# A change to a kernel

A Trainium2 kernel in raw Bass. Each change is traced through the code before it is run; then its result is given, and at the end why.

## The inputs

From the reference program:

~~~python
D_MODEL = 1024
BATCH = 1
SEQ = 512
DEPTH = 2
GRID_W = 64
CTX_LEN = 256
HEAD_DIM = 64
N_MIXERS = 4
GROUP_HEADS = D_MODEL // (N_MIXERS * HEAD_DIM)
GROUP_WIDTH = GROUP_HEADS * HEAD_DIM
KV_HEADS = GROUP_HEADS // 2
KV_WIDTH = KV_HEADS * HEAD_DIM
Q_BLOCK = 128
WINDOW = 128
ROPE_THETA = 10000.0
GLA_DK = HEAD_DIM // 2
GLA_KW = GROUP_HEADS * GLA_DK
GLA_GATE_RANK = 16
GLA_GATE_TAU = 16.0
GLA_CHUNK = 64
MLSTM_CHUNK = 64
D_FF = 4 * D_MODEL
N_MOD = 6
EPS = 1e-6
NEG = -1e30
IN_SPLITS = (GROUP_WIDTH, KV_WIDTH, KV_WIDTH,
             GROUP_WIDTH, KV_WIDTH, KV_WIDTH,
             GLA_KW, GLA_KW, GROUP_WIDTH, GROUP_WIDTH, 2 * GLA_GATE_RANK,
             GROUP_WIDTH, GROUP_WIDTH, GROUP_WIDTH, GROUP_WIDTH,
             2 * GROUP_HEADS, 2 * GROUP_HEADS)
IN_WIDTH = sum(IN_SPLITS)
kernel_name = 'hybrid_parallel_heads_dit_block'
_drawn_inputs = setup_inputs
def setup_inputs(seed: int = 0) -> dict:
    key = jax.random.key(seed)
    ks = jax.random.split(key, 24)
    f32 = jnp.float32
    nrm = lambda k, shape, s: jax.random.normal(k, shape, f32) * s
    D = D_MODEL
    return {
        'x': nrm(ks[0], (BATCH, SEQ, D), 1.0),
        'c': nrm(ks[1], (BATCH, D), 1.0),
        'ctx': nrm(ks[2], (BATCH, CTX_LEN, D), 1.0),
        'c_ctx': nrm(ks[3], (D,), 1.0),
        'w_mod': nrm(ks[4], (DEPTH, D, N_MOD * D), 0.5 * D ** -0.5),
        'b_mod': nrm(ks[5], (DEPTH, N_MOD * D), 0.02),
        'g_norm1': 1.0 + nrm(ks[6], (DEPTH, D), 0.02),
        'g_norm2': 1.0 + nrm(ks[7], (DEPTH, D), 0.02),
        'w_in': nrm(ks[8], (DEPTH, D, IN_WIDTH), D ** -0.5),
        'g_q_a': 1.0 + nrm(ks[9], (DEPTH, HEAD_DIM), 0.02),
        'g_k_a': 1.0 + nrm(ks[10], (DEPTH, HEAD_DIM), 0.02),
        'g_q_b': 1.0 + nrm(ks[11], (DEPTH, HEAD_DIM), 0.02),
        'g_k_b': 1.0 + nrm(ks[12], (DEPTH, HEAD_DIM), 0.02),
        'sink_b': nrm(ks[13], (DEPTH, GROUP_HEADS), 0.5),
        'w_gla_gate': nrm(ks[14], (DEPTH, 2, GLA_GATE_RANK, GLA_KW), GLA_GATE_RANK ** -0.5),
        'b_gla_gate': nrm(ks[15], (DEPTH, 2, GLA_KW), 0.1),
        'g_gla_out': 1.0 + nrm(ks[16], (DEPTH, HEAD_DIM), 0.02),
        'b_mlstm_i': nrm(ks[17], (DEPTH, 2, GROUP_HEADS), 0.1),
        'b_mlstm_f': 3.0 + nrm(ks[18], (DEPTH, 2, GROUP_HEADS), 0.5),
        'g_mlstm_out': 1.0 + nrm(ks[19], (DEPTH, HEAD_DIM), 0.02),
        'w_out': nrm(ks[20], (DEPTH, D, D), D ** -0.5),
        'w_mlp1': nrm(ks[21], (DEPTH, D, D_FF), D ** -0.5),
        'w_mlp2': nrm(ks[22], (DEPTH, D_FF, D), D_FF ** -0.5),
    }
def setup_inputs(seed=0):
    import zlib
    import numpy as np
    out = dict(_drawn_inputs(seed))
    spreads = {}
    factors = {'g_norm1': 6.718,
     'g_norm2': 4.381,
     'g_q_a': 8.0,
     'g_k_a': 8.0,
     'g_q_b': 8.0,
     'g_k_b': 8.0,
     'sink_b': 8.0,
     'b_gla_gate': 8.0,
     'g_gla_out': 8.0,
     'b_mlstm_i': 64.0,
     'g_mlstm_out': 64.0}
    for name, (base, spread) in spreads.items():
        noise = np.random.default_rng([zlib.crc32(name.encode()), seed]).standard_normal(out[name].shape)
        drawn = base * np.exp(spread * noise) if base else spread * noise
        out[name] = __import__('jax').numpy.asarray(drawn.astype(out[name].dtype))
    for name, factor in factors.items():
        out[name] = (out[name] * factor).astype(out[name].dtype)
    return out
~~~

## The kernel

This version passes the check below. Parts that the changes do not touch are left out, as marked.

~~~python
import numpy as np
import concourse.bass as bass
from concourse import mybir
F32 = mybir.dt.float32
F32R = mybir.dt.float32r
BF16 = mybir.dt.bfloat16
U8 = mybir.dt.uint8
ALU = mybir.AluOpType
ACT = mybir.ActivationFunctionType
AX_X = mybir.AxisListType.X
P = 128
D_MODEL = 1024
SEQ = 512
CTX = 256
T = SEQ + CTX
DEPTH = 2
GRID_W = 64
HD = 64
KD = D_MODEL // P
TILES = T // P
LAT_TILES = SEQ // P
GLA_DK = 32
GATE_RANK = 16
GLA_TAU = 16.0
# ... lines 25 to 32 left out
QUARTERS = 4
# ... lines 34 to 44 left out
Q_ROWS = 8
M_ROWS = Q_ROWS * (QUARTERS - 1)
ROW_SLOTS = (0, 2, 4, 5)
ROW_AT = (4, 8, 17, 21, 25, 29, 33, 37)
ROWS = M_ROWS + len(ROW_AT)
# ... lines 50 to 99 left out
    def add(self, k=1):
        self.n += k
        return self.at(0)
# ... lines 103 to 113 left out
def build(nc, x_in, ctx_in, w_big, w_mod, vecs, consts, gla_gate, rows, out):
# ... lines 115 to 124 left out
    xT = keep("xT", [KD, T])
# ... lines 126 to 143 left out
    gs = keep("gs", [KD, 2])
# ... lines 145 to 171 left out
    TB = T * 4
    RH = cur[0]
    RS = RH + KD * TB
    RU = RS + KD * TB
    RV = RU + 16 * TB
    END = RV + 6 * 260 * 4 + 6 * 256 * 4 + 6 * 512 * 4
    assert END <= nc.sbuf_usable_end, (END, nc.sbuf_usable_end)
    h_hi = place("h_hi", RH, [KD, T], F32R)
# ... lines 180 to 185 left out
    first_mod = [place(f"first_mod{j}", a, [KD, WC]) for j, a in enumerate(first_at)]
# ... lines 187 to 193 left out
    tmp = [place(f"tmp{i}", RV + i * TB, [T]) for i in range(8)]
# ... lines 195 to 209 left out
    HALF = T // 2
    OPB = 4 * HALF * 4
    op_at = (RU + KD * TB, RU + KD * TB + 2 * OPB, RV + OPB)
    op_hi = [place(f"op_hi{r}", a, [4, HALF], F32R) for r, a in enumerate(op_at)]
    op_lo = [place(f"op_lo{r}", a + OPB, [4, HALF], F32R) for r, a in enumerate(op_at)]
    op_t = [place(f"op_t{r}", a + OPB, [4, HALF]) for r, a in enumerate(op_at)]
    t2b = place("t2b", RV, [4, HALF])
    row_cm = place("row_cm", RV + 3 * OPB, [D_MODEL])
    x_add = place("x_add", RH, [2, 2, HALF])
    sqt = [hid[:, 2 * i:2 * i + 2, HALF:T] for i in range(2)]
    sqa = [hid[:, 2 * i:2 * i + 2, 0:HALF] for i in range(2)]
# ... lines 221 to 232 left out
    op_hi1 = [place(f"op_hi1{r}", a, [4, HALF1], F32R) for r, a in enumerate(op1_at)]
    op_lo1 = [place(f"op_lo1{r}", a + OPB1, [4, HALF1], F32R) for r, a in enumerate(op1_at)]
    op_t1 = [place(f"op_t1{r}", a + OPB1, [4, HALF1]) for r, a in enumerate(op1_at)]
# ... lines 236 to 286 left out
    op_cache = nc.dram_tensor("op_cache", (7, 2, P, 4 * HALF), F32).ap()
# ... lines 288 to 295 left out
    def sem(name):
        if name not in S:
            S[name] = nc.alloc_semaphore(name)
        return S[name]
    def tile_landed(name):
        return sem(f"tile_landed{('11', '12', '21', '22').index(name)}")
    def cols(j, n=1):
        return slice(j * P, (j + n) * P)
# ... lines 304 to 448 left out
    with blk:
        @blk.sync
        def _(sp):
# ... lines 452 to 463 left out
                mods.add()
            def load_w(idx, w):
                if w == PROJ:
                    sp.wait_ge(sem("mw_lo"), 2 * PHASES * (QUARTERS - 1) + 24)
                elif w == PROJ + 2:
                    sp.wait_ge(sem("big_done"), slot_done(PROJ - 1) + 2 * PHASES * QUARTERS - 2)
                elif w == PROJ + 3:
                    sp.wait_ge(sem("lo_ready"), w - 1)
                elif w > 0:
                    sp.wait_ge(sem("lo_ready"), w)
                sp.dma_start(raw_of(w)[:], idx).then_inc(landed(w)[0], 16)
                wts.add()
            def load_row(i):
                if i > M_ROWS:
                    sp.wait_ge(sem("row_done"), i)
                at = i % 2 * D_MODEL
                sp.dma_start(row_w, w_mod[MODS_1 + i // 2][:, at:at + D_MODEL]).then_inc(sem("row_landed"), 16)
            def load_block(name, i, part):
                b = ("11", "12", "21", "22").index(name)
                n = PROJ + part * BLOCKS + b
                if isinstance(i, int):
                    src = wslot(n + 2 * BLOCKS * i)
                else:
                    src = w_big[bass.ds(i[0] * (2 * BLOCKS) + n + 2 * BLOCKS * i[1], 1)].rearrange(
                        "o p (k m) -> p (o k) m", k=KD)
                sp.dma_start(mlp_raw[name][:], src).then_inc(tile_landed(name), 16)
            def wslot(n):
                return w_big[n].rearrange("p (k m) -> p k m", k=KD)
            def mslot(n):
                return w_mod[n].rearrange("p (k m) -> p k m", k=KD)
            load_w(wslot(0), 0)
            for i in range(FIRST_MODS // 2):
                for j in (i, FIRST_MODS // 2 + i):
                    sp.dma_start(first_mod[j][:], mslot(j)).then_inc(slot_landed(j), 16)
            load_mod(mslot(FIRST_MODS))
            load_w(wslot(1), 1)
            sp.wait_ge(sem("x_trans"), TILES)
            sp.dma_start(mod_b[:], mslot(FIRST_MODS + 1)).then_inc(sem(f"tile_landed{TILES - 1}"), 16)
            mods.add()
            sp.dma_start(cload[:], consts[:, C_KEEP:C_ALL]).then_inc(sem("masks_landed"), 16)
            sp.wait_ge(sem("cs_ready"), 1)
            sp.dma_start(cs_row.rearrange("o (k p) -> p (o k)", p=P), cs[:, :, 0],
                         allow_slow_non_contiguous=True).then_inc(sem("row_landed"), 16)
            for l in range(DEPTH):
                sp.dma_start(rowc[:], rows[l:l + 1, :].to_broadcast([P, rows.shape[1]])).then_inc(sem("lay_landed"), 16)
                sp.dma_start(wg[:], gla_gate[l]).then_inc(sem("lay_landed"), 16)
                w0, d0 = l * PROJ, l * LAYER_SLOTS
                for s in range(IN_SLOTS):
# ... lines 512 to 524 stand in the diff
                                     xT[:, ks, :]).then_inc(sem("x_kept"), 16)
                if l == 0:
                    load_mod(mslot(out_mod(l, 0)))
                sp.wait_ge(sem("qk_ready"), 6 * (l + 1))
                sp.wait_ge(sem("x_kept"), 16 * KEEP_PARTS * (l + 1))
                sp.wait_ge(sem("trb_done"), sum(len(key_span(m, j)[1]) > 2 for i in range(l) for m, j, _ in att_pairs(i)) + 1)
                sp.dma_start(xT[:], x_keep.rearrange("p (k t) -> p k t", k=KD)).then_inc(sem("x_back"), 16)
                load_w(wslot(d0 + IN_SLOTS + 2), w0 + IN_SLOTS + 2)
                if l == 0:
                    load_mod(mslot(out_mod(l, 1)))
                load_w(wslot(d0 + IN_SLOTS + 3), w0 + IN_SLOTS + 3)
                if l == DEPTH - 1:
                    def load1(name, n, q):
                        sp.dma_start(mlp_raw1[name][:], wslot(d0 + PROJ + 2 * BLOCKS * q + n)).then_inc(tile_landed(name), 16)
                    def block1(name, q):
                        load1(name, ("11", "12", "21", "22").index(name), q)
                    def op_store1(P_):
                        sp.wait_ge(sem("op_lo"), OP1 + 4 + P_)
                        for x, t in enumerate((op_hi1, op_lo1)):
                            sp.dma_start(op_cache1[P_, x].rearrange("p (k t) -> p k t", k=4),
                                         t[P_ % 3][:].bitcast(F32)).then_inc(slot_landed(P_ % 3), 16)
                    def op_load1(P_, q, q_before, P_before):
                        sp.wait_ge(sem("big_done"), big1(q_before, P_before, 1))
                        for x, t in enumerate((op_hi1, op_lo1)):
                            sp.dma_start(t[P_ % 3][:].bitcast(F32),
                                         op_cache1[P_, x].rearrange("p (k t) -> p k t", k=4)).then_inc(slot_landed(P_ % 3), 16)
                    sp.wait_ge(sem("row_done"), ROWS)
                    block1("11", 0)
                    sp.wait_ge(sem("big_done"), slot_done(w0 + IN_SLOTS))
                    block1("21", 0)
                    block1("22", 0)
                    sp.wait_ge(sem("lo_ready"), 2 * PROJ)
                    block1("12", 0)
                    for q in range(QUARTERS):
                        def operand1(P_):
                            if q == 0:
                                op_store1(P_)
                            elif P_ >= 3:
                                op_load1(P_, q, q, P_ - 3)
                        more = q + 1 < QUARTERS
                        for P_ in range(4):
                            operand1(P_)
                        operand1(4)
                        sp.wait_ge(sem("mw_lo"), lo1(q, 2, 1))
                        load1("21", BLOCKS, q)
                        operand1(5)
                        if q > 0:
                            operand1(6)
                        sp.wait_ge(sem("mw_lo"), lo1(q, 4, 1))
# ... lines 574 to 582 left out
                        if more:
                            op_load1(2, q + 1, q, 5)
                            op_load1(0, q + 1, q, 6)
                            for s, name in enumerate(B_TILES):
# ... lines 587 to 609 left out
                def mlp_loads(i, off, first, last):
# ... lines 611 to 618 left out
                    def op_store(P_):
                        sp.wait_ge(sem("op_lo"), 4 + P_)
                        for x, t in enumerate((op_hi, op_lo)):
                            sp.dma_start(op_cache[P_, x].rearrange("p (k t) -> p k t", k=4),
                                         t[buf(P_)][:].bitcast(F32)).then_inc(slot_landed(buf(P_)), 16)
                    def op_load(P_, ahead=0):
                        sp.wait_ge(sem("big_done"), bigs.at(2 * op_user_before(P_) + 2 + 2 * PHASES * ahead))
                        for x, t in enumerate((op_hi, op_lo)):
# ... lines 627 to 700 left out
                load_row(M_ROWS)
# ... lines 702 to 709 left out
        def _(gp):
            def low(n, r, src=raw[0]):
                gp.wait_ge(sem("hi_ready"), n)
                for x in range(LOW_PARTS):
                    ks = slice(x * KD // LOW_PARTS, (x + 1) * KD // LOW_PARTS)
# ... lines 715 to 722 left out
            def T_(name):
                return c.setdefault(name, Tally())
# ... lines 725 to 825 left out
        def _(act):
# ... lines 827 to 829 left out
            def T_(name):
                return c.setdefault(name, Tally())
# ... lines 832 to 851 left out
            nc.scalar.activation(cs[:, :, 0], vcol[0][:, V_C:V_C + KD], ACT.Exp, scale=-1.0)
            nc.scalar.activation(cs[:, :, 1], vcol[0][:, V_CC:V_CC + KD], ACT.Exp,
                                 scale=-1.0).then_inc(sem("c_exp"), 1)
            for j in range(TILES):
# ... lines 856 to 860 left out
                nc.scalar.activation(xT[:, :, cols(j)], pair(j).rearrange("p (k t) -> p k t", k=KD),
                                     ACT.Copy).then_inc(sem("x_in"), 1)
            def square(k, n_t, x_total):
# ... lines 864 to 866 left out
                nc.scalar.activation(tmp[k % 2][:, 0:n_t], xT[:, k, 0:n_t], ACT.Square).then_inc(sem("sq_ready"), 1)
                if k == KD - 1:
                    T_("acc").add(KD - 2)
            def rstd(at, src):
                act.wait_ge(sem("ms_ready"), T_("ms").add())
                step(nc.scalar.activation(tmp[3][:, at], src, ACT.Ln, bias=eps[:, 0:1], scale=1.0 / D_MODEL))
                nc.scalar.activation(tmp[3][:, at], tmp[3][:, at], ACT.Exp, scale=-0.5).then_inc(sem("rstd_ready"), 1)
            def norm_mlp(l, n_t, high_w, high_second, keep_first):
                h_mlp, op_hi = h_mlps[l], op_his[l]
                sh = modt[l][:].rearrange("p (m c) -> p m c", c=2)
                act.wait_ge(sem("ms_ready"), T_("ms").add())
                h = n_t // 2
                for th in range(2):
                    at = slice(th * h, (th + 1) * h)
                    step(nc.scalar.activation(tmp[3][:, at], bank(4, th * h, h), ACT.Ln, bias=eps[:, 0:1],
                                              scale=1.0 / D_MODEL))
                    nc.scalar.activation(tmp[3][:, at], tmp[3][:, at], ACT.Exp,
                                         scale=-0.5).then_inc(sem("rstd_ready"), 1)
                f0 = T_("hm").n
                def modulated(th, k):
                    act.wait_ge(sem("t_ready"), T_("t").add())
                    if (th, k) == (0, 0):
                        for c_i, a, b in x_spans(l, th):
                            ins = nc.scalar.activation(op_hi[0][:, 0, a:b], h_mlp[:, 0, a:b], ACT.Identity,
                                                       bias=sh[:, 24, c_i:c_i + 1], scale=gs[:, 0, c_i:c_i + 1])
                        ins.then_inc(sem("op_hi"), 1)
                    for c_i, a, b in x_spans(l, th):
                        ins = nc.scalar.activation(h_mlp[:, k, a:b], h_mlp[:, k, a:b], ACT.Identity,
                                                   bias=sh[:, 24 + k, c_i:c_i + 1], scale=gs[:, k, c_i:c_i + 1])
                    ins.then_inc(sem("h_mlp"), 1)
                def high(k):
                    act.wait_ge(sem("h_mlp"), f0 + k + 1)
                    ins = nc.scalar.activation(op_hi[k // 4][:, k % 4, 0:h], h_mlp[:, k, 0:h], ACT.Copy)
                    if k < 4 or k == KD - 1:
                        ins.then_inc(sem("op_hi"), 1)
                for k in range(KD + 1):
                    if k < KD:
                        modulated(0, k)
                    if k >= 2:
                        high(k - 1)
                    if k == 4:
                        high_w(1, 0)
                high_w(1, 1)
                T_("hm").add(2 * KD)
                for k in range(KD):
                    modulated(1, k)
                    if k == 3:
                        high_w(2, 0)
                        if l == 1:
                            high_second()
                        high_w(2, 1)
                        keep_first(0)
                        keep_first(1)
                    elif k == 4 and l == 0:
                        high_second()
            def keep_sum(n, to, src):
                act.wait_ge(sem("big_done"), n)
                nc.scalar.activation(to, src, ACT.Copy).then_inc(sem("kept"), 1)
            def norm(l, which, n_t, x_total, split=None):
                parts = [(0, 0, SEQ)] + ([(1, SEQ, T)] if n_t == T else [])
                hn = T_("h")
                t_n, hh_n = T_("t"), T_("h_hi")
                if l == 1 and which == 1:
                    rstd(slice(0, HALF), bank(4, 0, HALF))
                else:
                    rstd(slice(0, n_t), bank(4, 0, n_t))
                if split is not None:
                    split_hi(split)
# ... lines 935 to 945 stand in the diff
                        hh_n.add()
                    for c_i, a, b in parts:
                        ins = nc.scalar.activation(tmp[4 + k % 2][:, a:b], tmp[k % 2][:, a:b], ACT.Identity,
                                                   bias=sh[:, m0 + k, c_i:c_i + 1], scale=gs[:, k, c_i:c_i + 1])
                    ins.then_inc(sem("h_full"), 1)
                    if k > 0:
                        act.wait_ge(sem("h_full"), hh_n.add())
                        nc.scalar.activation(h_hi[:, k, 0:n_t], tmp[4 + k % 2][:, 0:n_t],
# ... lines 954 to 960 stand in the diff
                step(nc.scalar.activation(ms, ms, ACT.Ln, bias=eps[:, 0:1], scale=1.0 / HD))
                return nc.scalar.activation(ms, ms, ACT.Exp, scale=-0.5)
            def sigmoid(l, which, e, src):
                step(nc.scalar.activation(e, src, ACT.Exp, scale=-1.0))
                step(nc.scalar.activation(e, e, ACT.Ln, bias=1.0))
                nc.scalar.activation(e, e, ACT.Exp, scale=-1.0).then_inc(sem("sigmoid_ready"), 1)
            def gla_step(l, q):
                n = n_q(l)
                def level_exp(li):
                    level_exp_q(li)
                    level_exp_k(li)
                def level_exp_q(li):
                    b = li % 2
                    act.wait_ge(sem("eq_raw"), 7 * l + li)
                    nc.scalar.activation(eqk[b][:, 0, 0:n], eqk[b][:, 0, 0:n], ACT.Exp,
                                         scale=1.0 / GLA_TAU).then_inc(sem("eq_ready"), 1)
                def level_exp_k(li):
                    b = li % 2
                    act.wait_ge(sem("ek_raw"), 7 * l + li)
                    nc.scalar.activation(eqk[b][:, 1, 0:n], eqk[b][:, 1, 0:n], ACT.Exp,
                                         scale=1.0 / GLA_TAU).then_inc(sem("ek_ready"), 1)
                def own_pairs(hf):
                    j0, nt = halves(l)[hf]
                    act.wait_ge(sem("x_kept"), 16 * KEEP_PARTS * (l + 1))
                    act.wait_ge(sem("lev_done"), 16 * l + hf + 1)
                    nc.scalar.activation(sacc[:, :, j0 * P:(j0 + nt) * P], heads_of(nt), ACT.Copy,
                                         scale=2.0).then_inc(sem("lev_copied"), 1)
                def widest(hf):
                    j0, nt = halves(l)[hf]
                    act.wait_ge(sem("lev_copied"), 4 * l + hf + 1)
                    act.wait_ge(sem("lev_done"), 16 * l + 2 + hf + 1)
                    for a in range(2):
                        r = slice(64 * a, 64 * a + 64)
                        t0 = 64 - 64 * a
                        dst = sacc[r, :, j0 * P:(j0 + nt) * P].rearrange("p h (t c) -> p h t c", c=P)
                        src = heads_of(nt)[r].rearrange("p h (t c) -> p h t c", c=P)
                        ins = nc.scalar.activation(dst[:, :, :, t0:t0 + 64], src[:, :, :, t0:t0 + 64], ACT.Copy)
                    ins.then_inc(sem("lev_copied"), 1)
                x = q - LEVELS_AT
                if q == 5:
                    act.wait_ge(sem("absf_ready"), l + 1)
                    step(nc.scalar.activation(lsf[64:128, :], lsf[64:128, :], ACT.Exp))
                    nc.scalar.activation(lsf[64:128, :], lsf[64:128, :], ACT.Ln,
                                         bias=1.0).then_inc(sem("softplusf_ready"), 1)
                elif q in (8, 9):
                    d = q - 8
                    act.wait_ge(sem("pre_done"), 2 * l + d + 1)
                    nc.scalar.activation(pre[d][:], bank(pre_bank(l, d), 0, T), ACT.Identity, bias=lvec(l, LV_BG + d),
                                         scale=1.0).then_inc(sem("pre_ready"), 1)
                elif q == 10:
# ... lines 1011 to 1013 left out
                    for d in range(2):
                        nc.scalar.activation(ls[d][:], ls[d][:], ACT.Ln, bias=1.0).then_inc(sem("softplus_ready"), 1)
# ... lines 1016 to 1020 left out
                elif q == 14:
                    act.wait_ge(sem("ex_raw"), l + 1)
                    nc.scalar.activation(ex[:], ex[:], ACT.Exp, scale=1.0 / GLA_TAU).then_inc(sem("ex_ready"), 1)
                    nc.scalar.activation(dex[:], dex[:], ACT.Exp, scale=1.0 / GLA_TAU).then_inc(sem("ex_ready"), 1)
# ... lines 1025 to 1042 left out
                elif x == 12:
                    for d in range(2):
                        nc.scalar.activation(bb[d][:, 0:n], bb[d][:, 0:n], ACT.Exp,
                                             scale=1.0 / GLA_TAU).then_inc(sem("bexp_ready"), 1)
# ... lines 1047 to 1076 left out
            def roots(l, i):
                n = prep_n(l, i)
                act.wait_ge(sem("msab_ready"), 6 * l + i + 1)
                nc.scalar.activation(rab[i % RABS][:, 0:n], bank(4, 0, n), ACT.Ln, bias=eps[:, 0:1],
                                     scale=1.0 / HD).then_inc(sem("lnab_done"), 1)
                act.wait_ge(sem("lnab_done"), 6 * l + i + 1)
                nc.scalar.activation(rab[i % RABS][:, 0:n], rab[i % RABS][:, 0:n], ACT.Exp,
                                     scale=-0.5).then_inc(sem("rab_ready"), 1)
# ... lines 1085 to 1088 left out
            def mod_out(i):
                act.wait_ge(sem("mod_used"), FIRST_MODS + 1 + i)
                for m in range(2):
                    at = 2 * (FIRST_MODS + i) + m
                    ins = nc.scalar.activation(modall[:, 2 * at:2 * at + 2], bank(6, 2 * m, 2), ACT.Identity,
                                               bias=lvec(0, LV_BMOD + at), scale=1.0)
                ins.then_inc(sem("mod_out"), 1)
            def probs(l, u, hb, a0, b0):
# ... lines 1097 to 1100 left out
                nc.scalar.activation(prob_of(u)[:, hb, 0:T - lo], bank(2 * hb, lo, T - lo), ACT.Exp,
                                     bias=nb[:, u % 2, hb:hb + 1], scale=1.0,
                                     accum_out=psum_e[:, jp, 2 * p + hb:2 * p + hb + 1]).then_inc(sem("exp_done"), 1)
            def in_proj(l):
                scale = {6: GLA_DK ** -0.5, 10: HD ** -0.5, 11: HD ** -0.5}
                pending = None
                for s in range(IN_SLOTS):
                    for m in range(2):
# ... lines 1109 to 1118 left out
                        if (s, m) in FEAT_OF:
# ... lines 1120 to 1122 left out
                            if f == 12:
                                ins = nc.scalar.activation(ft[f][:], pair(g, 0, T), ACT.Identity,
                                                           bias=lvec(l, LV_GB), scale=1.0)
                            else:
                                ins = nc.scalar.activation(ft[f][:, 0:n], pair(g, 0, n), ACT.Copy,
                                                           scale=scale.get(f, 1.0))
# ... lines 1129 to 1135 left out
            def attention(l):
# ... lines 1137 to 1156 left out
                for u, (m, j, p) in enumerate(pairs):
# ... lines 1158 to 1162 left out
                    if m == 1:
                        for hb in range(2):
                            h = p + 2 * hb
                            ins = nc.scalar.activation(es[:, u // 2 % 2, 2 * p + hb:2 * p + hb + 1], rowc[:, h:h + 1], ACT.Exp,
                                                       bias=nb[:, u % 2, hb:hb + 1], scale=1.0)
# ... lines 1168 to 1170 left out
                    if GATE_U <= u < GATE_U + 3:
                        half = ro[:, 0:n_q(l) // P, 256:512]
                        if u == GATE_U:
                            act.wait_ge(sem("vt_ready"), 10 * (l + 1))
                            half_sig = nc.scalar.activation(half, half, ACT.Exp, scale=-1.0)
                        elif u == GATE_U + 1:
                            half_sig = nc.scalar.activation(half, half, ACT.Ln, bias=1.0)
                        else:
                            half_sig = nc.scalar.activation(half, half, ACT.Exp, scale=-1.0)
# ... lines 1180 to 1186 left out
            def mlstm(l):
# ... lines 1188 to 1192 left out
                def decays(s):
                    for d in range(2):
# ... lines 1195 to 1198 left out
                        for h in range(4):
                            ins = nc.scalar.activation(wb[s % 2][:, d, h, :], bank(d, h * P, P), ACT.Exp,
                                                       bias=col[:, j, 0, d, h:h + 1], scale=-1.0)
                        ins.then_inc(sem("w_ready"), 1)
                def weigh_inter(s):
                    for d in range(2):
# ... lines 1205 to 1208 left out
                        for h in range(4):
                            ins = nc.scalar.activation(t1[:, d, h, :], bank(6 + h % 2, (2 * d + h // 2) * 65, 65), ACT.Copy,
                                                       scale=col[:, j, 1, d, h:h + 1])
# ... lines 1212 to 1223 left out
            def finish(l):
# ... lines 1225 to 1235 left out
                for i, k in enumerate(TURNS):
# ... lines 1237 to 1357 left out
            def mlp_quarter(l, n_t, first, last, norm_next=False):
                h = n_t // 2
                mt = modt[l][:].rearrange("p (m c) -> p m c", c=2)
                def past_sums(P_, c_):
                    if P_ in SCALED:
# ... lines 1363 to 1366 left out
                        for a in range(2):
                            for c_i, t0, t1_ in x_spans(0, 1):
                                ins = nc.scalar.activation(x_add[:, c_, a, t0 - h:t1_ - h], sums_[:, a, t0 - h:t1_ - h],
                                                           ACT.Copy, scale=mt[:, 40 + 4 * nh + 2 * c_ + a, c_i:c_i + 1])
# ... lines 1371 to 1385 left out
                def square_x(P_, c_):
# ... lines 1387 to 1394 left out
                    nc.scalar.activation(to, xT[:, 4 * nh + 2 * c_:4 * nh + 2 * c_ + 2, th * h:(th + 1) * h],
# ... lines 1396 to 1433 left out
                if norm_next:
# ... lines 1435 to 1437 left out
                    rstd(slice(HALF, T), bank(5, 0, HALF))
                    T_("acc").add(5)
            x_total = 0
            for l in range(DEPTH):
# ... lines 1442 to 1465 left out
                if l == DEPTH - 1:
# ... lines 1467 to 1470 left out
                    for i, (k0, k1) in enumerate(OUT_PARTS[:2]):
# ... lines 1472 to 1479 left out
                norm_mlp(l, n_t, high_w, lambda: high_a(2, n_t, True), lambda c_: keep_sum(
                    big.at(c_ + 1), hid[:, 2 * c_:2 * c_ + 2, 0:HALF], banks_of(0, c_, HALF)))
# ... lines 1482 to 1502 left out
        def _(dve):
            c = {}
            def T_(name):
                return c.setdefault(name, Tally())
# ... lines 1507 to 1564 left out
            def row_at(l, q):
                if l == 1 and q == 1:
                    row_bias(0, M_ROWS)
                if l == 1 and q in ROW_AT:
                    i = ROW_AT.index(q)
                    dve.wait_ge(sem("row_landed"), 16 * (2 + M_ROWS // 2 + 1 + i + 1))
                    row_sum(row_w, row_c, m_first + M_ROWS + i)
                    if i == len(ROW_AT) - 1:
                        row_bias(M_ROWS, ROWS)
            def tile_sum(j):
                dve.wait_ge(sem("sq_ready"), j + 1)
                v.tensor_reduce(tmp[4][:, cols(j)], sqx[j % 2][:].rearrange("p k t -> p t k"), AX_X,
                                ALU.add).then_inc(sem("acc_added"), 1)
            def low_w0():
                dve.wait_ge(sem("hi_ready"), 1)
                v.tensor_tensor(w_lo[0][:], raw[0][:], w_hi[0][:].bitcast(F32), ALU.subtract).then_inc(sem("lo_ready"), 1)
            def add_square(k, n_t):
                if 0 < k < KD - 1:
                    dve.wait_ge(sem("sq_ready"), T_("sq").n + k + 1)
                    if k >= 2:
                        dve.wait_ge(sem("acc_added"), T_("acc").n + k - 1)
                    v.tensor_tensor(tmp[2][:, 0:n_t], tmp[0][:, 0:n_t] if k == 1 else tmp[2][:, 0:n_t],
                                    tmp[k % 2][:, 0:n_t], ALU.add).then_inc(sem("acc_added"), 1)
                if k == KD - 1:
                    T_("sq").add(KD)
                    T_("acc").add(KD - 2)
            def norm(l, which, n_t):
                mt = modt[l][:].rearrange("p (m c) -> p m c", c=2)
                m0 = 8 if which == 1 else 32
                first = l == 0 and which == 1
                def first_rows(j):
                    dve.wait_ge(sem("mod_used"), 2 * j + 2)
                    v.tensor_copy(mod_rows[:, j % 2 * 512:j % 2 * 512 + 512], bank(7)).then_inc(sem("mod_rows_ready"), 1)
                def first_gain(j):
                    dve.wait_ge(sem("mod_cols"), j + 1)
                    for m in (2 * j, FIRST_MODS + 2 * j):
                        ins = v.tensor_tensor(mt[:, m:m + 2, :], bank(6, 2 * m, 4).rearrange("p (m c) -> p m c", c=2),
                                              bc(lvec(0, LV_BMOD + m, 2), 2), ALU.add)
                    step(ins)
                    ins = v.scalar_tensor_tensor(gs[:, 2 * j:2 * j + 2, :], mt[:, m0 + 2 * j:m0 + 2 * j + 2, :], 1.0,
                                                 bc(lvec(0, LV_G1 + 2 * j, 2), 2), ALU.add, ALU.mult)
                    if j == KD // 2 - 1:
                        ins.then_inc(sem("mod_out"), 1)
                        dve.wait_ge(sem("mod_out"), 1)
                    else:
                        step(ins)
                if first:
                    first_rows(0)
                    low_w0()
                    first_gain(0)
                else:
                    dve.wait_ge(sem("mod_out"), mod_n.at(1))
# ... lines 1617 to 1623 stand in the diff
                        dve.wait_ge(sem("h_full"), T_("hf").n + 1)
                    v.tensor_tensor(h_lo[:, k, 0:n_t], tmp[4 + k % 2][:, 0:n_t], h_hi[:, k, 0:n_t].bitcast(F32),
                                    ALU.subtract).then_inc(sem("h_ready"), 1)
                for k in range(KD):
                    ahead = first and k > 0 and k % 2 == 0
                    if ahead:
                        low(k - 1)
# ... lines 1631 to 1637 stand in the diff
                    if k >= 1 and not ahead:
                        low(k - 1)
                    if first and k in (1, 3):
                        first_rows(2 + k // 2)
                low(KD - 1)
                if first:
                    make_masks()
                T_("hf").add(KD)
            def maxima(l, u, hb, sa0, sb0, e0):
                m, j, p = att_pairs(l)[u]
                lo, _, _ = key_span(m, j)
                h = p + 2 * hb
                ready = sem("nbb_ready" if hb else "nba_ready")
                dve.wait_ge(*((sem("sca_done"), sa0 + u + 1), (sem("scb_done"), sb0 + u + 1))[hb])
                if u >= 2:
                    dve.wait_ge(sem("exp_done"), e0 + 2 * u - 2)
                    if att_pairs(l)[u - 2][0] == 1:
                        dve.wait_ge(sem("es_ready"), sinks_to(l, u - 2))
                if m == 0:
                    v.tensor_reduce(nb[:, u % 2, hb:hb + 1], bank(2 * hb, lo, T - lo), AX_X, ALU.max,
                                    negate=True).then_inc(ready, 1)
                else:
                    step(v.tensor_reduce(mx[:, u % 2, hb:hb + 1], bank(2 * hb, lo, T - lo), AX_X, ALU.max,
                                         negate=True))
                    v.tensor_tensor(nb[:, u % 2, hb:hb + 1], mx[:, u % 2, hb:hb + 1], nsink[:, h:h + 1],
                                    ALU.min).then_inc(ready, 1)
            def in_proj(l):
                pending = None
                for s in range(IN_SLOTS):
                    for m in range(2):
                        q = 4 * s + 2 * m
                        if pending is not None and (s, m) in GROUPS:
                            mod_out(pending)
                            pending = None
                        if in_mod(l, s, m) is not None and s == 0:
                            pending = in_mod(l, s, m)
                            mod_copy(bank(7, 256 * (1 - m), WC), 2 - m)
                        elif in_mod(l, s, m) is not None:
                            sum_n.add()
                            mod_n.add()
                        gla_step(l, q)
                        if (s, m) == GROUPS[-1]:
                            maxima(l, 0, 0, T_("sca").n, T_("scb").n, T_("exp").n)
                            maxima(l, 0, 1, T_("sca").n, T_("scb").n, T_("exp").n)
                            normed(l, 5)
                        if (s, m) in GROUPS:
                            big.add()
                            if (s, m) not in FEAT_OF:
# ... lines 1686 to 1801 left out
            def gate_gain(l, which):
                nj = n_q(l) // P
                half = ro[:, 0:nj, which * 256:(which + 1) * 256]
                gain = rowc[:, 4 + 256 * which:260 + 256 * which].unsqueeze(1).to_broadcast([P, nj, 256])
# ... lines 1806 to 1854 left out
            def mlstm_gates(l, part):
                gates = ft[12]
                R, F = slice(0, 36), slice(64, 100)
# ... lines 1858 to 1879 left out
                elif part in (2, 3):
                    if part == 2:
                        step(v.tensor_tensor(r1[R, :], gates[R, :], gates[F, :], ALU.subtract))
                    for s in range(TILES // 2 * (part - 2), TILES // 2 * (part - 1)):
                        for d in range(2):
                            j = ORDER[d][s]
                            r = slice(32 * d, 32 * d + 4)
# ... lines 1887 to 1891 left out
                        if s < TILES - 1:
                            for d in range(2):
                                j, jn = ORDER[d][s], ORDER[d][s + 1]
                                r = slice(32 * d, 32 * d + 4)
                                f = slice(64 + 32 * d, 68 + 32 * d)
# ... lines 1897 to 1930 left out
            lat, ctx_ = slice(0, SEQ), slice(SEQ, T)
# ... lines 1932 to 2071 left out
            def finish(l):
# ... lines 2073 to 2082 left out
                for i, k in enumerate(TURNS):
# ... lines 2084 to 2089 left out
            def residual(l, n_t, k, ga):
# ... lines 2091 to 2093 left out
                for c_i, a, b in [(0, 0, SEQ)] + ([(1, SEQ, T)] if n_t == T else []):
                    ins = v.scalar_tensor_tensor(xT[:, k, a:b], pair(k, a, b - a), mt[:, ga + k, c_i:c_i + 1],
                                                 xT[:, k, a:b], ALU.mult, ALU.add)
# ... lines 2097 to 2100 left out
            def norm_mlp(l, n_t, first_sums, low_first, low_second):
# ... lines 2102 to 2106 left out
                step(v.scalar_tensor_tensor(gs[:, :, 0:nc_], mt[:, 32:32 + KD, 0:nc_], 1.0,
                                            bc(lvec(l, LV_G2, KD), nc_), ALU.add, ALU.mult))
                def scaled(th, k):
                    at = slice(th * h, (th + 1) * h)
                    v.tensor_tensor(h_mlp[:, k, at], xT[:, k, at], tmp[3][:, at], ALU.mult).then_inc(sem("t_ready"), 1)
                first_sums()
                dve.wait_ge(sem("rstd_ready"), T_("rstd").add())
# ... lines 2114 to 2125 left out
                dve.wait_ge(sem("rstd_ready"), T_("rstd").add())
# ... lines 2127 to 2196 left out
            def mlp_quarter1(q):
# ... lines 2198 to 2209 left out
                def residual1(g):
                    dve.wait_ge(sem("big_done"), big1(q, A_PHASES + g // 2, g % 2))
                    v.scalar_tensor_tensor(xT[:, g, 0:SEQ], bank(4 + g % 4), mt[:, 40 + g, 0:1], xT[:, g, 0:SEQ],
# ... lines 2213 to 2337 left out
            def mlp_quarter(l, n_t, i, first, last, norm_next=False):
                h = n_t // 2
                mt = modt[l][:].rearrange("p (m c) -> p m c", c=2)
                def evict(P_, c_):
# ... lines 2342 to 2350 left out
                    else:
                        nh, th = {7: (0, 0), 8: (0, 0), 9: (1, 1), 10: (0, 1), 11: (1, 1), 12: (0, 1), 13: (1, 0)}[P_]
                        dve.wait_ge(sem("x_done"), xd.at(2 * (P_ - 7) + c_ - 1))
                        if th == 1:
                            dve.wait_ge(sem("x_scaled"), xsc.at(2 * (P_ - 9) + c_ + 1))
                            k = 4 * nh + 2 * c_
                            v.tensor_tensor(xT[:, k:k + 2, h:n_t], xT[:, k:k + 2, h:n_t], x_add[:, c_],
                                            ALU.add).then_inc(sem("x_done"), 1)
                            return
                        for g in (2 * c_, 2 * c_ + 1):
                            k = 4 * nh + g
                            b = g + (4 if P_ % 7 in Y_PHASES else 0)
                            for c_i, t0, t1_ in x_spans(l, th):
                                ins = v.scalar_tensor_tensor(xT[:, k, t0:t1_], bank(b, t0 - th * h, t1_ - t0),
                                                             mt[:, 40 + k, c_i:c_i + 1], xT[:, k, t0:t1_],
# ... lines 2366 to 2478 left out
            for l in range(DEPTH):
# ... lines 2480 to 2538 left out
                sum_first(0, big.at(3), 0, hid[:, 0:2, 0:HALF], HALF)
                low_a(l, n_t, 2, True)
                low_w(2, 1)
                sum_first(1, big.at(4), 0, hid[:, 2:4, 0:HALF], HALF)
# ... lines 2543 to 2571 left out
        def _(pe):
            c = {}
            def T_(name):
                return c.setdefault(name, Tally())
# ... lines 2576 to 2648 left out
            def feature_group(g, r, m, mov, n_t, ready=None, step=None, late=None):
                spans = [(0, SEQ)] + ([(SEQ, T)] if n_t == T else [])
                if late is not None:
                    for x, (w, hl) in enumerate(passes(r)):
# ... lines 2653 to 2660 left out
                for k in range(KD):
                    if ready is not None:
                        pe.wait_ge(ready[0], ready[1] + k + 1)
                    for q, (w, hl) in enumerate(passes(r)):
# ... lines 2665 to 2673 left out
            def norm_sum(n_t, acc=tmp[2], n=KD - 2, last=None):
                pe.wait_ge(sem("acc_added"), T_("acc").add(n))
                all_ones = ones[:, 0:1].to_broadcast([P, P])
                parts = [(bank(4), slice(0, SEQ))] + ([(bank(5, 0, CTX), slice(SEQ, T))] if n_t == T else [])
                for to, at in parts:
                    ins = mm(to, all_ones, acc[:, at], start=True, stop=last is None)
                if last is not None:
                    pe.wait_ge(sem("sq_ready"), last)
                    for to, at in parts:
                        ins = mm(to, all_ones, tmp[(KD - 1) % 2][:, at], start=False, stop=True)
# ... lines 2684 to 2748 left out
            def level(l, x):
# ... lines 2750 to 2762 left out
                for t in range(nt):
                    for h in range(4):
                        r = slice(32 * h, 32 * h + 32)
# ... lines 2766 to 2791 left out
            def scores(l, u, e0):
# ... lines 2793 to 2795 left out
                ra, rb = slice(0, 64), slice(64, 128)
                if masks:
                    for hb in range(2):
                        if u >= 1:
                            pe.wait_ge(sem("exp_done"), e0 + 2 * u - 1 + hb)
                        for x_, (mk, at) in enumerate(masks):
# ... lines 2802 to 2817 left out
            def in_proj(l):
                h0 = T_("h").n
                pending = False
                for s in range(IN_SLOTS):
                    r = wts.n % 2
                    for m in range(2):
# ... lines 2824 to 2837 left out
                        if (s, m) == (0, 0):
                            feature_pair(0, r, (h_hi, h_lo), (n_q(l), T), (sem("h_ready"), h0),
# ... lines 2840 to 2842 left out
                        elif (s, m) in FEAT_OF:
                            feature_group(g, r, m, (h_hi, h_lo), n_q(l) if FEAT_OF[s, m] in Q_FEATS else T,
                                          step=(l, 4 * s + 2 * m), late=n_w if s == 1 else None)
                        else:
                            j0, n = token_tiles(l, s, m)
                            for j in range(j0, j0 + n):
                                for k in range(KD):
                                    for q, (w, hl) in enumerate(passes(r)):
                                        ins = mm(group_at(g, (j - j0) * 256, 256), (h_hi, h_lo)[hl][:, k, cols(j)],
# ... lines 2852 to 2862 left out
            def attention(l):
# ... lines 2864 to 2886 left out
                def values(u):
# ... lines 2888 to 2896 left out
                    for t, kt in enumerate(keys):
# ... lines 2898 to 2935 left out
            def mlstm(l):
# ... lines 2937 to 2945 left out
                def query_key(s):
                    for d in range(2):
# ... lines 2948 to 2950 left out
                        for p_ in range(2):
                            for hf in range(2):
                                r = slice(64 * hf, 64 * hf + 64)
# ... lines 2954 to 2970 left out
                def inter(s):
                    for d in range(2):
# ... lines 2973 to 2976 left out
                        for p_ in range(2):
                            for hf in range(2):
                                r = slice(64 * hf, 64 * hf + 64)
# ... lines 2980 to 3016 left out
            def out_proj(l, n_t):
# ... lines 3018 to 3022 left out
                for s in range(OUT_SLOTS):
                    r = wts.n % 2
                    pe.wait_ge(sem("lo_ready"), wts.add())
                    if s == 0:
                        for k in range(KD):
# ... lines 3028 to 3037 left out
                            for m in range(2):
                                for q, (w, hl) in enumerate(passes(r)):
# ... lines 3040 to 3058 left out
            def turn_x(k, done):
# ... lines 3060 to 3062 left out
                for j in range(LAT_TILES):
                    to = bank(4 + j // 2, j % 2 * P, P) if k == KD - 1 else bank(j, k % 4 * P, P)
                    ins = nc.tensor.transpose(to, xT[:, k, cols(j)], ident)
                if k in (3, 6, 7):
                    ins.then_inc(sem("x_trans"), 1)
            def mlp_quarter1(q):
                def product1(P_):
# ... lines 3070 to 3073 left out
                    def term(g, k):
                        for x, (w, hl) in enumerate(w3):
# ... lines 3076 to 3079 left out
                    for c_ in range(2):
# ... lines 3081 to 3089 left out
                        if P_ == 0 and q == 0:
                            for k in range(4):
                                for x, (w, hl) in enumerate((w3[0], w3[2], w3[1])):
# ... lines 3093 to 3106 left out
                def part_group(s, m, kh):
# ... lines 3108 to 3110 left out
                    for k in range(4 * kh, 4 * kh + 4):
# ... lines 3112 to 3115 left out
                        for x, (w, hl) in enumerate(passes(r)):
# ... lines 3117 to 3140 left out
            def product(P_, n_t, first):
# ... lines 3142 to 3146 left out
                def term(g, k):
                    for q, (w, hl) in enumerate(w3):
# ... lines 3149 to 3152 left out
                for c_ in range(2):
# ... lines 3154 to 3168 left out
                    if P_ == 0 and first:
                        for k in range(4):
                            for q, (w, hl) in enumerate((w3[0], w3[2], w3[1])):
# ... lines 3172 to 3198 left out
            def half_sum(th):
                pe.wait_ge(sem("acc_added"), T_("acc").add(4 if th == 1 else 1))
                all_ones = ones[:, 0:1].to_broadcast([P, P])
                for a in range(2):
                    ins = mm(bank(4 + th, 0, HALF), all_ones, sqa[th][:, a, :], start=(a == 0), stop=(a == 1 and th == 1))
                if th == 0:
                    pe.wait_ge(sem("sq_ready"), TILES + 2 * KD)
                    for a in range(2):
                        ins = mm(bank(4, 0, HALF), all_ones, sqt[1][:, a, :], start=False, stop=(a == 1))
                ins.then_inc(sem("ms_ready"), 1)
            for l in range(DEPTH):
                n_t = T if l == 0 else SEQ
                if l == 0:
# ... lines 3212 to 3215 left out
                    norm_sum(T, tmp[4], TILES)
# ... lines 3217 to 3287 left out
def _constants():
# ... lines 3289 to 3311 left out
    for i, h in enumerate(LEVELS):
# ... lines 3313 to 3357 left out
~~~

## The check

Each version is built for the chip and then run in the instruction-level simulator with its race detector on. The run must end, and the outputs must be finite and agree with the reference within bounds. A version can fail by a data race, a semaphore race, a deadlock, NaN or inf, wrong values, a read of memory that it has not written, or a refusal by the build. The simulator fills memory that was never written with NaN and refuses most reads of bytes that still belong to an earlier tile. The race detector takes semaphore waits and drains, with what follows from them, as order. Queue order serves between TensorE's matmuls and transposes, except in the row-tile case below; on another engine it does not order a compute instruction's write after an earlier compute instruction's read, whatever the distance. It also counts as data races, when nothing orders them, two engines on one PSUM bank and 32-partition quadrant, reads included; two matmuls from different row tiles of one tiling mode into one bank and quadrant; and two Pool instructions in which different Q7 cores both read or both write the same 16 partitions, the cores being counted from each operand's start partition. A wait on an engine's compute instruction covers its earlier compute instructions. Most reads of SBUF or PSUM bytes last written under another tensor's name are refused, padding included.

## Change 1, to the kernel above

~~~diff
--- before.py
+++ after.py
@@ -512,13 +512,14 @@
                     for m in range(2):
                         if in_mod(l, s + 1, m) is not None:
                             load_mod(mslot(in_mod(l, s + 1, m)))
+                        if m == 0:
+                            for i, q in enumerate(ROW_AT):
+                                if l == 1 and i > 0 and (q - 1) // 4 == s:
+                                    load_row(M_ROWS + i)
                         if m == 0 and w0 + s != PROJ:
                             load_w(wslot(d0 + s + 2), w0 + s + 2)
-                    for i, q in enumerate(ROW_AT):
-                        if l == 1 and i > 0 and (q - 1) // 4 == s:
-                            load_row(M_ROWS + i)
                     if s == 0:
-                        sp.wait_ge(sem("t_ready"), KD + 3 * KD * l)
+                        sp.wait_ge(sem("t_ready"), (KD, 4 * KD + 1)[l])
                     if s < KEEP_PARTS:
                         ks = slice(s * KD // KEEP_PARTS, (s + 1) * KD // KEEP_PARTS)
                         sp.dma_start(x_keep.rearrange("p (k t) -> p k t", k=KD)[:, ks, :],
@@ -935,11 +936,16 @@
                 sh = modt[l][:].rearrange("p (m c) -> p m c", c=2)
                 m0 = 0 if which == 1 else 24
                 for k in range(KD):
+                    if l == 1 and which == 1 and k == 0:
+                        act.wait_ge(sem("t_ready"), t_n.add())
+                        for c_i, a, b in ((0, HALF, SEQ), (1, SEQ, T)):
+                            nc.scalar.activation(h_hi[:, 0, a:b], tmp[0][:, a:b], ACT.Identity,
+                                                 bias=sh[:, m0, c_i:c_i + 1], scale=gs[:, 0, c_i:c_i + 1])
                     act.wait_ge(sem("t_ready"), t_n.add())
                     if k >= 2:
                         act.wait_ge(sem("h_ready"), hn.n + k - 1)
                     if k == 0:
-                        for c_i, a, b in parts:
+                        for c_i, a, b in [(0, 0, HALF)] if l == 1 and which == 1 else parts:
                             ins = nc.scalar.activation(h_hi[:, 0, a:b], tmp[0][:, a:b], ACT.Identity,
                                                        bias=sh[:, m0, c_i:c_i + 1], scale=gs[:, 0, c_i:c_i + 1])
                         ins.then_inc(sem("h_hi_ready"), 1)
@@ -954,7 +960,7 @@
                                              ACT.Copy).then_inc(sem("h_hi_ready"), 1)
                     if l == 0 and which == 1 and k == 5:
                         split_hi(1)
-                    elif l == 1 and which == 1 and k == 2:
+                    elif l == 1 and which == 1 and k == KD - 1:
                         split_hi(PROJ + 1)
                 hn.add(KD)
             def rsqrt_mean(ms):
@@ -1617,7 +1623,12 @@
                     nc_ = 2 if which == 1 else 1
                     step(v.scalar_tensor_tensor(gs[:, :, 0:nc_], mt[:, m0:m0 + KD, 0:nc_], 1.0,
                                                 bc(lvec(l, LV_G1 if which == 1 else LV_G2, KD), nc_), ALU.add, ALU.mult))
-                dve.wait_ge(sem("rstd_ready"), T_("rstd").add(2 if l == 1 and which == 1 else 1))
+                dve.wait_ge(sem("rstd_ready"), T_("rstd").add())
+                halved = l == 1 and which == 1
+                if halved:
+                    v.tensor_tensor(tmp[0][:, HALF:T], xT[:, 0, HALF:T], tmp[3][:, HALF:T],
+                                    ALU.mult).then_inc(sem("t_ready"), 1)
+                    dve.wait_ge(sem("rstd_ready"), T_("rstd").add())
                 def low(k):
                     dve.wait_ge(sem("h_hi_ready"), T_("hhi").add())
                     if k == 0:
@@ -1631,7 +1642,8 @@
                         first_gain(k // 2)
                     if k >= 2:
                         dve.wait_ge(sem("h_full"), T_("hf").n + k - 1)
-                    v.tensor_tensor(tmp[k % 2][:, 0:n_t], xT[:, k, 0:n_t], tmp[3][:, 0:n_t],
+                    rest = slice(0, HALF if halved and k == 0 else n_t)
+                    v.tensor_tensor(tmp[k % 2][:, rest], xT[:, k, rest], tmp[3][:, rest],
                                     ALU.mult).then_inc(sem("t_ready"), 1)
                     if first and k == 0:
                         first_rows(1)
~~~

### Trace

1. The hunks, in order.
   - SP, in-projection slot loop: `load_row(M_ROWS + i)` moves ahead of `load_w(... s + 2)`. This touches `row_w`, `row_landed`, `row_done` and the raw weight slots.
   - SP: the `t_ready` threshold goes from `KD + 3*KD*l` to `(KD, 4*KD+1)[l]`.
   - ACT `norm`, layer 1, which 1: an extra `t_ready` wait, then a write of `h_hi[:, 0, 384:768]` in two spans. The old k=0 write shrinks to columns 0:384.
   - ACT: `split_hi(PROJ + 1)` moves from k=2 to k=7.
   - DVE `norm`: `rstd_ready` is waited for in two steps, with a new product into `tmp[0][:, 384:768]` between them.
   - DVE: the k=0 product writes only columns 0:384 in the halved case.

2. `t_ready` counts. Layer 0 norm 1 gives 8. Layer 0 `norm_mlp` gives `scaled` once per (th, k), which is 16, so the total is 24. Layer 1 norm 1 now gives 1 + 8, ending at 33. The SP constant `4*KD+1` is 33, and for layer 0 it stays 8. On ACT one Tally, `T_("t")`, serves both `norm` and `norm_mlp`. The added `t_n.add()` waits for 25, the next for 26 (k=0), and k=7 waits for 33. The later `norm_mlp` therefore starts at 34, as its DVE side does. Every increment comes from DVE, so no wait can be met by a different increment. The counts agree.

3. `rstd_ready`: does the first increment belong to columns 384:768? ACT issues `rstd(slice(HALF, T), bank(5, 0, HALF))` at the end of `mlp_quarter` under `norm_next`, and `rstd(slice(0, HALF), bank(4, 0, HALF))` on entering `norm`. The upper half is first. DVE formerly added 2 to its Tally; it now adds 1 twice, with the same end value. The new product reads only `tmp[3][:, HALF:T]` after the first, and the k=0 remainder reads `tmp[3][:, 0:HALF]` after the second. ACT's write of the lower columns in between is disjoint.

4. Is `xT[:, 0, 384:768]` final when the new product reads it? Layer 0's last updates to the upper half are the `th == 1` entries (phases 9 to 12), done by DVE with `x_done` increments. `half_sum(1)` waits for `acc_added`, built from squares of all upper-half chunks, and leads to the first `rstd_ready`. DVE waits on that, so its own earlier writes to `xT` are covered by semaphores and not by queue order alone. The late phase 13 is (1, 0), touching lower columns only. Closed.

5. Does the early write of `tmp[0]`, before the lower-half sum is finished, hit someone's bytes? `tmp[0]` lies at RV..RV+3072, under `t2b` (RV, 6144 bytes). `op_hi[2]` starts at RV+OPB = RV+6144, which is `tmp[2]`; `row_cm` starts at `tmp[6]`. So only `t2b` is printed there. Its users are in left-out lines, but the name and place fit the operand-preparation temporary beside `op_t`. The operands prepared with it feed PE products before the upper-half sum, so the semaphore chain through `ms_ready` and `rstd_ready` covers the uses that can be inferred. PE reads `sqa[0]` and `sqt[1]` for the lower half, both views of `hid`. Whether `hid` avoids RV is not printed; RU + 8 TB is where the operand buffers begin, which suggests that it ends below. No conflict is shown, though this rests partly on unseen lines.

6. The early write of `h_hi[:, 0, 384:768]` covers RH+1536..RH+3072, which is `x_add[:, 0, 1]`. The DVE read of `x_add` in phase 12 raises `x_done`, which leads to the squares, `ms_ready`, `rstd_ready`, and then the new `t_ready`. ACT waits on that before writing. In addition ACT has by then issued its `rstd(0:HALF)`, gated by `half_sum(0)`, so PE has finished phase 13. The write is ordered against other PE work as well.

7. Coverage and consumers for k=0. The spans (0: 384..512), (1: 512..768) and (0: 0..384) tile 768 columns. Modulation columns 0 and 1 match the old split at SEQ. `gs` has both columns since `nc_` is 2, and `step(...)` waits before the products. `h_hi_ready` is raised after the last span, and a wait on that instruction covers ACT's earlier two, so `low(0)` reads a complete chunk. The later `tmp[4 + k % 2]` activation at k=0 reads all of `tmp[0]` after both `t_ready` values.

8. Reuse of `tmp[0]` at k=2: DVE waits `h_full` for `T_("hf").n + 1`. That is ACT's k=0 `tmp[4]` write, issued after all k=0 reads of `tmp[0]`. `rest` returns to 0:n_t for k above 0. At k=1 `tmp[1]` is a separate buffer. Operands are SBUF fp32 with all 128 partitions from partition 0, so no quadrant or alignment rule of the Trainium skill is touched.

9. Deadlock within the norm: DVE product, first `rstd_ready` already promised; ACT's lower `rstd` needs PE's `half_sum(0)`, which needs `acc_added` and `sq_ready` from work issued before either `norm`. ACT's new wait at 25 needs only DVE's new product, which precedes DVE's second `rstd_ready` wait. ACT's lower `rstd` also precedes its `t_ready` waits, so there is no cycle.

10. `split_hi(PROJ + 1)` at k=7: who needs it sooner? ACT's k=2..7 waits are on `t_ready`, `h_ready` and `h_full`, from DVE's product and `low` and ACT itself. PE's first group is slot 0, weight PROJ. `load_w(PROJ + 3)` waits `lo_ready` for `w - 1` = PROJ + 2, so it arrives later. `load_w(PROJ + 2)` waits on `big_done` alone, so its raw buffer already had to be free of PROJ + 1's unsplit data with the split at k=2. Order among splits stays PROJ, then PROJ + 1.

11. Moved `load_row`. By `(q - 1) // 4`: q=8 gives s=1, 17 gives 4, 21 gives 5, 25 gives 6, 29 gives 7, 33 gives 8, 37 gives 9. Trip s=1: i=1 waits `row_done` 25, the sum at q=4, DVE's slot 1. Could that need weight 3, which now stands behind it on SP? Slot 1 uses weight 1, and preparing slot 2 uses weight 2, skipped here by `w0 + s != PROJ` and loaded elsewhere. Trip s=5: i=3 waits for 27, the sum at q=17, in slot 4; load 7 stands behind it. Trip s=9: waits for 31, the sum at q=33, in slot 8; load 11 stands behind. In every trip the awaited sum lies in slot s or earlier and the delayed weight belongs to s+2. No cycle appears.

12. `row_w` reuse: the load still waits `row_done` = M_ROWS + i, and DVE's sum waits `row_landed` for exactly that row. Only one row is in flight, so the shared `row_landed` cannot be filled by a neighbour, which is the hazard that the Trainium skill's DMA page describes for two transfers on one semaphore. The x_keep store still comes after its `t_ready` wait in slot 0; later parts only queue behind row waits that slots up to s satisfy. The lines consuming those parts wait on `x_kept`.

13. Weighing: every changed count balances and no cycle is found. The riskiest access is the early `tmp[0][:, HALF:T]` write over `t2b`'s bytes, ordered by `dve.wait_ge(sem("rstd_ready"), T_("rstd").add())`, which follows the upper-half sum. The unseen users of `t2b`, `hid` and `row_w` leave some doubt. A pass is the forecast.

Verdict before the run: it passes the check (chance of passing: 86 in 100).

### Result

The version passed the check.

## Why change 1 passed

A near version read memory that it had not written, or went out of bounds:

~~~text
RuntimeError: Attempt to read data for sbuf tensor tmp3_119 (id: 76) accessed memory that's potentially conflicting with
  - op_hi2_148 (line 116, 
~~~

From that version to this one:

~~~diff
--- before.py
+++ after.py
@@ -939,11 +939,12 @@
                     if l == 1 and which == 1 and k == 0:
                         act.wait_ge(sem("t_ready"), t_n.add())
-                        nc.scalar.activation(h_hi[:, 0, 0:HALF], tmp[0][:, 0:HALF], ACT.Identity,
-                                             bias=sh[:, m0, 0:1], scale=gs[:, 0, 0:1])
+                        for c_i, a, b in ((0, HALF, SEQ), (1, SEQ, T)):
+                            nc.scalar.activation(h_hi[:, 0, a:b], tmp[0][:, a:b], ACT.Identity,
+                                                 bias=sh[:, m0, c_i:c_i + 1], scale=gs[:, 0, c_i:c_i + 1])
                     act.wait_ge(sem("t_ready"), t_n.add())
                     if k >= 2:
                         act.wait_ge(sem("h_ready"), hn.n + k - 1)
                     if k == 0:
-                        for c_i, a, b in [(0, HALF, SEQ), (1, SEQ, T)] if l == 1 and which == 1 else parts:
+                        for c_i, a, b in [(0, 0, HALF)] if l == 1 and which == 1 else parts:
                             ins = nc.scalar.activation(h_hi[:, 0, a:b], tmp[0][:, a:b], ACT.Identity,
                                                        bias=sh[:, m0, c_i:c_i + 1], scale=gs[:, 0, c_i:c_i + 1])
@@ -1626,5 +1627,5 @@
                 halved = l == 1 and which == 1
                 if halved:
-                    v.tensor_tensor(tmp[0][:, 0:HALF], xT[:, 0, 0:HALF], tmp[3][:, 0:HALF],
+                    v.tensor_tensor(tmp[0][:, HALF:T], xT[:, 0, HALF:T], tmp[3][:, HALF:T],
                                     ALU.mult).then_inc(sem("t_ready"), 1)
                     dve.wait_ge(sem("rstd_ready"), T_("rstd").add())
@@ -1642,5 +1643,5 @@
                     if k >= 2:
                         dve.wait_ge(sem("h_full"), T_("hf").n + k - 1)
-                    rest = slice(HALF if halved and k == 0 else 0, n_t)
+                    rest = slice(0, HALF if halved and k == 0 else n_t)
                     v.tensor_tensor(tmp[k % 2][:, rest], xT[:, k, rest], tmp[3][:, rest],
                                     ALU.mult).then_inc(sem("t_ready"), 1)
~~~

The place that could most easily have broken is which half of `tmp[3]` exists after the first `rstd_ready`. ACT issues `rstd(slice(HALF, T), bank(5, 0, HALF))` at the end of `mlp_quarter`, and `rstd(slice(0, HALF), bank(4, 0, HALF))` only on entering `norm`. DVE's first wait therefore promises columns 384:768 and nothing else. The passing line reads just those, `tmp[3][:, HALF:T]`; the remainder, `slice(0, HALF ...)`, comes after the second `dve.wait_ge(sem("rstd_ready"), T_("rstd").add())`.

The near version multiplied by `tmp[3][:, 0:HALF]` after the first wait. `tmp[3]` occupies RV+9216 to RV+12288. `op_hi[2]` occupies RV+6144 to RV+12288, so those columns could still be last written under `op_hi2`. The message names exactly that pair, `tmp3` and `op_hi2`. As printed it does not name the reading instruction, but of the lines that differ only this early `tensor_tensor` reads `tmp[3]` columns that ACT has not yet promised. The ACT spans and `rest` differ only to match the chosen half.

The rule that decides, that most reads of bytes last written under another tensor's name are refused, comes from the check, and the message shows it applied. The counts also hold: `t_ready` is 8 + 16 + 9 = 33, as SP's `4 * KD + 1` asks.

The trace in hindsight. The forecast was right. Step 3 decided it: "The upper half is first."

Step 11 holds. Its phrase "skipped here by `w0 + s != PROJ`" is to be read of the loop: weight 2 would be loaded in trip s=0, the only trip where that condition fails for layer 1. At s=1 the load runs, for weight 3.

Step 5 rested on left-out users of `t2b` and the unprinted place of `hid`; step 10 on left-out raw-buffer and split lines; step 12 on consumers of `x_kept`. The pass settles these doubts for the simulator, not for the chip. Step 13 named the `tmp[0]` write as riskiest; the near run points to the `tmp[3]` read, which step 3 had closed.

To carry over. When a wait for two increments is split so that work starts after the first, check which half the producer finishes first, and that the early work reads only that half, above all where the buffer shares bytes with another tensor.
